# A change to a kernel

A Trainium2 kernel in raw Bass. Each change is traced through the code before it is run; then its result is given, and at the end why.

## The inputs

From the reference program:

~~~python
D_MODEL = 1024
BATCH = 1
SEQ = 1024
DEPTH = 1
GRID_W = 64
CTX_LEN = 256
HEAD_DIM = 64
N_Q_HEADS = 12
N_KV_HEADS = 4
Q_PER_KV = N_Q_HEADS // N_KV_HEADS
ATTN_WIDTH = N_Q_HEADS * HEAD_DIM
KV_WIDTH = N_KV_HEADS * HEAD_DIM
N_FOURIER_GROUPS = 4
FOURIER_GROUP_DIM = 64
FOURIER_WIDTH = N_FOURIER_GROUPS * FOURIER_GROUP_DIM
MIX_WIDTH = FOURIER_WIDTH + ATTN_WIDTH
IN_WIDTH = FOURIER_WIDTH + ATTN_WIDTH + 2 * KV_WIDTH
Q_BLOCK = 128
ROPE_BASE = 10000.0
N_EXPERTS = 16
EC_CAPACITY_FACTOR = 2
D_EXPERT = 2048
N_MOD = 6
NORM_EPS = 1e-6
kernel_name = "hymba_fnet_gqa_ec_moe_dit"
_drawn_inputs = setup_inputs
def setup_inputs(seed: int = 0) -> dict:
    key = jax.random.key(seed)
    ks = jax.random.split(key, 20)
    f32 = jnp.float32
    nrm = lambda k, shp, s: jax.random.normal(k, shp, f32) * s
    return {
        "x": nrm(ks[0], (BATCH, SEQ, D_MODEL), 1.0),
        "c": nrm(ks[1], (BATCH, D_MODEL), 1.0),
        "ctx": nrm(ks[2], (BATCH, CTX_LEN, D_MODEL), 1.0),
        "c_ctx": nrm(ks[3], (D_MODEL,), 1.0),
        "w_mod": nrm(ks[4], (DEPTH, D_MODEL, N_MOD * D_MODEL), 0.5 * D_MODEL ** -0.5),
        "b_mod": nrm(ks[5], (DEPTH, N_MOD * D_MODEL), 0.02),
        "norm_mix_g": 1.0 + nrm(ks[6], (DEPTH, D_MODEL), 0.1),
        "norm_ffn_g": 1.0 + nrm(ks[7], (DEPTH, D_MODEL), 0.1),
        "w_in": nrm(ks[8], (DEPTH, D_MODEL, IN_WIDTH), D_MODEL ** -0.5),
        "w_four": nrm(ks[9], (DEPTH, N_FOURIER_GROUPS, FOURIER_GROUP_DIM, FOURIER_GROUP_DIM), FOURIER_GROUP_DIM ** -0.5),
        "q_norm_g": 1.0 + nrm(ks[10], (DEPTH, HEAD_DIM), 0.1),
        "k_norm_g": 1.0 + nrm(ks[11], (DEPTH, HEAD_DIM), 0.1),
        "w_out": nrm(ks[12], (DEPTH, MIX_WIDTH, D_MODEL), MIX_WIDTH ** -0.5),
        "w_router": nrm(ks[13], (DEPTH, D_MODEL, N_EXPERTS), D_MODEL ** -0.5),
        "w_gate": nrm(ks[14], (DEPTH, N_EXPERTS, D_MODEL, D_EXPERT), D_MODEL ** -0.5),
        "w_up": nrm(ks[15], (DEPTH, N_EXPERTS, D_MODEL, D_EXPERT), D_MODEL ** -0.5),
        "w_down": nrm(ks[16], (DEPTH, N_EXPERTS, D_EXPERT, D_MODEL), D_EXPERT ** -0.5),
        "final_norm_g": 1.0 + nrm(ks[17], (D_MODEL,), 0.1),
    }
def setup_inputs(seed=0):
    import zlib
    import numpy as np
    out = dict(_drawn_inputs(seed))
    spreads = {}
    factors = {'ctx': 8.0,
     'c_ctx': 3.504,
     'b_mod': 4.156,
     'norm_mix_g': 4.409,
     'norm_ffn_g': 3.05,
     'q_norm_g': 8.0,
     'k_norm_g': 8.0}
    for name, (base, spread) in spreads.items():
        noise = np.random.default_rng([zlib.crc32(name.encode()), seed]).standard_normal(out[name].shape)
        drawn = base * np.exp(spread * noise) if base else spread * noise
        out[name] = __import__('jax').numpy.asarray(drawn.astype(out[name].dtype))
    for name, factor in factors.items():
        out[name] = (out[name] * factor).astype(out[name].dtype)
    return out
~~~

## The kernel

This version passes the check below. Parts that the changes do not touch are left out, as marked.

~~~python
from contextlib import ExitStack
import numpy as np
import concourse.bass as bass
from concourse import mybir
P = 128
# ... lines 6 to 11 stand in the diff
FG, FD = 4, 64
FW = FG * FD
QW, KW = NQ * HD, NKV * HD
IN = FW + QW + 2 * KW
QK = QW + KW
NH = NQ + NKV
E = 16
DE = 2048
CAP = 2 * N // E
GRID = 64
EPS = 1e-6
ROOT = float(D) ** 0.5
KD = D // P
TL, TC = N // P, L // P
TS = TL + TC
KEYS = N + L
HALF = N // 2
UC = 512
# ... lines 30 to 69 left out
def build(nc, a, out):
    ctx = ExitStack()
    def dram(name, shape, dt):
        return nc.dram_tensor(name, shape, dt, kind="Internal").ap()
    def sem(name):
        return ctx.enter_context(nc.semaphore(name))
    def sb(name, shape, dt=F32, where=ctx):
        return where.enter_context(nc.sbuf_tensor(name, shape, dt))
    x_d = a["x"].rearrange("b (t p) d -> (b t) p d", p=P)
    ctx_d = a["ctx"].rearrange("b (t p) d -> (b t) p d", p=P)
    out_d = out.rearrange("b (t p) d -> (b t) p d", p=P)
    out_rows = out.rearrange("b n d -> (b n) d")
    w_mod, w_in = a["w_mod"], a["w_in"]
    def row(v):
        return v.partition_broadcast(P)
    q_d = dram("q_scratch", [TL, NQ, HD, 2 * P], F32)
    mod_d = dram("mod_scratch", [4 * D], F32)
    h2_d = dram("h2_scratch", [N, D], F32)
    acc_d = dram("acc_scratch", [N, D], F32)
    with ctx:
        psum = ctx.enter_context(nc.psum_tensor("banks", [P, 8, 512], F32))
        ident = sb("ident", [P, P])
        ones = sb("ones", [P, P])
        G1, SH2, SC2, G2 = range(4)
        eps_c = sb("eps_c", [P, 2])
        K = ExitStack()
# ... lines 96 to 107 stand in the diff
def after(eng, sem_, v):
    if not (isinstance(v, int) and v <= 0):
        eng.wait_ge(sem_, v)
def nc_phase_a(nc, sem, a, psum, ident, ones, eps_c, ks, vs, f_tok, q_d, mod_d, x_d, ctx_d, w_mod, w_in):
    KB = 1024
    base = (nc.sbuf_base + 63) // 64 * 64
    def at(name, shape, dt, off):
        return nc.alloc_sbuf_tensor_at(name, shape, dt, offset=base + off)
    NCH = IN // UC
# ... lines 117 to 132 left out
    c_rows = at("a_c_rows", [2, 2 * D], F32, 144 * KB)
    acc = at("a_acc", [P, 2, UM], F32, 152 * KB)
    mrow = at("a_mrow", [1, 2 * UM], F32, 154 * KB)
    first_acc = [at(f"a_first{i}", [P, 2, UM], F32, o * KB) for i, o in enumerate((136, 138, 152))]
    small = 156 * KB
    g_qk = at("a_g_qk", [P, 2, HD], F32, small)
    vec = at("a_vec", [5 * KD, P], F32, small + 512)
    c_sig = at("a_c_sig", [P, KD, 2], F32, small + 1024)
    bg_col = at("a_bg_col", [P, 3 * KD], F32, small + 1088)
    mod_col = at("a_mod_col", [P, 2, 2, KD], F32, small + 1184)
    stat = at("a_stat", [P, 2, 4], F32, small + 1312)
    ss = at("a_ss", [P, 4, NH], F32, small + 1344)
# ... lines 145 to 150 stand in the diff
    ab = at("f_ab", [P, 2, 3, P], F32, 27 * KB)
    mid = at("f_mid", [P, 2], F32, 30 * KB)
    dft = at("f_dft", [P, 2, TH, HALF], F32, 64 * KB)
    pm = [at(f"f_pm{i}", [P, TH, FW], F32, (8 + 4 * i) * KB) for i in range(2)]
    AB = (4, 7)
    slot_at = (16, 24, 0, 8, 96, 104, 112, 120)
    slot = [at(f"a_slot{i}", [P, KD, UM], F32, o * KB) for i, o in enumerate(slot_at)]
    s = {n: sem("a_" + n) for n in (
        "ident_done", "small_in", "kv_tab", "rope_in", "vec_t", "silu_done", "c_row_done", "c_col_done", "cols_done", "unit_used",
# ... lines 160 to 166 stand in the diff
    ring_in = [sem(f"a_ring_in{i}") for i in range(RING)]
    NC_UNITS, NR_UNITS = 2 * D // UM, 4 * D // UM
    XT, PJ, QT, MB = 0, 2, 5, 7
    def lat(n):
# ... lines 171 to 177 left out
    with nc.Block() as block:
        @block.sync
        def _(sp):
# ... lines 181 to 184 left out
            for u in range(NC_UNITS):
                sp.dma_start(slot[u][:, :, :].rearrange("p k n -> p (k n)"), w_mod[u]).then_inc(unit_in[u], 16)
            for c in (1, 0, 2):
                sp.dma_start(w_raw[:, c, :, :].rearrange("p k n -> p (k n)"), w_in[c]).then_inc(w_raw_in[c], 16)
# ... lines 189 to 192 left out
            def load(i):
# ... lines 194 to 199 left out
                sp.dma_start(ring[i % RING][:, :, :], w_mod[u:u + 2, :, part].rearrange("u p n -> p u n")).then_inc(ring_in[i % RING], 16)
            def row_store(n):
                sp.wait_ge(s["row_ev"], n + 1)
                sp.dma_start(mod_d[n * 2 * UM:(n + 1) * 2 * UM].unsqueeze(0), mrow[:, :]).then_inc(s["row_out"], 16)
            def store(n):
                sp.wait_ge(s["qlo_done"], qt_count(n + 1))
                for par in range(2):
                    rows_ = slice(par * HD, (par + 1) * HD)
                    if lat(n):
                        sp.dma_start(q_d[n].rearrange("(j b) d n -> b d j n", b=2)[par],
                                     qst[rows_, 0:6, :, :].rearrange("p j a n -> p j (a n)").bitcast(F32)).then_inc(s["q_out"], 16)
                    for h in range(2):
                        sp.dma_start(ks[h * HD:(h + 1) * HD, par:NKV:2, n * P:(n + 1) * P].bitcast(F32), qst[rows_, 6:8, h, :].bitcast(F32)).then_inc(s["k_out"], 16)
            def tables():
# ... lines 214 to 217 left out
                sp.dma_start(chan[:, :, :], a["chan"].rearrange("a p n -> p a n")).then_inc(s["chan_in"], 16)
                sp.wait_ge(s["wf_zero"], 1)
                for g in range(FG):
                    h = g % 2
                    sp.dma_start(wf[h * FD:(h + 1) * FD, g // 2, h * FD:(h + 1) * FD], a["w_four"][0, g]).then_inc(s["wf_in"], 16)
            for n in range(TS + 2):
                if n == TL:
                    tables()
                for i in range(3) if n < TL else ():
                    load(4 * n + i)
                if 0 < n <= TL:
# ... lines 229 to 239 stand in the diff
            pool.memset(ones[:, :], 1.0)
            pool.memset(eps_c[:, 0:1], -0.5)
            pool.memset(eps_c[:, 1:2], EPS * D)
            pool.wait_ge(s["pool_order"], 1)
            pool.affine_select(out=ident[:, :], in_=ident[:, :], compare_op=ALU.not_equal, fill=1.0,
                               base=0, pattern=[[-1, P]], channel_multiplier=1).then_inc(s["ident_done"], 1)
            pool.memset(ss[:, 2, :], -0.5)
            pool.memset(ss[:, 3, :], EPS * HD).then_inc(s["eps_done"], 1)
            pool.wait_ge(s["eps_done"], 1)
            def rstd(n):
                st = stat[:, n % 2, :]
                pool.wait_ge(s["ss_done"], n + 1)
                pool.tensor_tensor(st[:, 1:2], st[:, 0:1], eps_c[:, 1:2], ALU.add).then_inc(s["mean_done"], 1)
                pool.wait_ge(s["mean_done"], n + 1)
                pool.tensor_tensor(st[:, 2:3], st[:, 1:2], eps_c[:, 0:1], ALU.pow).then_inc(s["rstd_done"], 1)
# ... lines 255 to 274 left out
        def _(act):
            def load_x(n):
                after(act, s["xT_done"], 2 * n)
                act.dma_start(xt[:, :], x_d[n] if lat(n) else ctx_d[n - TL]).then_inc(s["x_in"], 16)
# ... lines 279 to 297 left out
            def high(n):
                act.wait_ge(s["hf_done"], 2 * n + 2)
                act.activation(h_hi[n % 2][:, :, :], h_f[n % 2][:, :, :], ACT.Copy).then_inc(s["hh_done"], 1)
            def weights(c, half):
# ... lines 302 to 308 left out
                act.activation(w_hi[:, c, k, :], w_raw[:, c, k, :], ACT.Copy).then_inc(s["wh_done"], 1)
            def out1(n):
# ... lines 311 to 313 left out
                act.activation(prj[:, 256:768], psum[:, PJ + 1, :], ACT.Copy).then_inc(s["ev1"], 1)
            def out0(n):
                act.wait_ge(s["pj0"], n + 1)
                act.activation(f_tok[:, n, :], psum[:, PJ, 0:FW], ACT.Copy)
                act.activation(prj[:, 0:256], psum[:, PJ, FW:UC], ACT.Copy).then_inc(s["ev0"], 1)
            def out2(n):
# ... lines 320 to 324 left out
                act.activation(vs[:, n, :, 0, :], psum[:, PJ + 2, KW:2 * KW].rearrange("p (h d) -> p h d", d=HD), ACT.Copy).then_inc(s["ev2"], 1)
            def queries(n):
                after(act, s["k_out"], 64 * n)
                after(act, s["q_out"], 32 * min(n, TL))
                for b in range(0 if lat(n) else 1, 2):
                    c0 = 0 if lat(n) or b == 0 else 2 * P
                    act.wait_ge(s["qt_done"], qt_count(n) + (b + 1 if lat(n) else 1))
                    act.activation(qst[:, 4 * b + c0 // P:4 * b + 4, 0, :],
                                   psum[:, QT + b, c0:].rearrange("p (h n) -> p h n", n=P), ACT.Copy).then_inc(s["qhi_done"], 1)
            def row(n):
                act.wait_ge(s["row_mm"], n + 1)
                after(act, s["row_out"], 16 * n)
                act.activation(mrow[:, :], psum[0:1, MB, :], ACT.Copy).then_inc(s["row_ev"], 1)
            def spectra():
                for i in range(2):
                    for c in range(2):
                        act.wait_ge(s["g_mm"], 2 * i + c + 1)
# ... lines 342 to 352 stand in the diff
                           psum[:, 6, 0:2 * KD].rearrange("p (j k) -> p j k", k=KD), ACT.Silu).then_inc(s["silu_done"], 1)
            square(0)
            normal(0)
            for i, u in enumerate(ON_PE):
                act.wait_ge(s["unit_used"], i + 1)
                act.activation(c_rows[:, i * UM:(i + 1) * UM], psum[0:2, 2 + i % 2, 0:UM], ACT.Copy).then_inc(s["c_row_done"], 1)
# ... lines 359 to 371 left out
            for n in range(TS + 2):
# ... lines 373 to 384 left out
                if n + 1 < TS:
                    turn(n + 1, 0)
                if n < TS and lat(n):
                    out0(n)
                if n == TS:
                    spectra()
                if n + 1 < TS:
                    turn(n + 1, 1)
                    if n + 2 < TS:
                        load_x(n + 2)
# ... lines 395 to 401 stand in the diff
            def link(ins):
                order[0] += 1
                ins.then_inc(s["dve_order"], 1)
                dve.wait_ge(s["dve_order"], order[0])
            def hv(ap):
                return ap.rearrange("p (h d) -> p h d", d=HD)
# ... lines 408 to 414 left out
            def values(n):
                dve.wait_ge(s["ev2"], n + 1)
                dve.tensor_tensor(vs[:, n, :, 1, :], hv(psum[:, PJ + 2, KW:2 * KW]), vs[:, n, :, 0, :].bitcast(F32), ALU.subtract).then_inc(s["v_done"], 1)
            def scaled(n):
# ... lines 419 to 423 left out
                dve.tensor_tensor(hv(qkn[:, QW:QK]), hv(prj[:, QW:QK]),
                                  g_qk[:, 1, :].unsqueeze(1).broadcast_to([P, NKV, HD]), ALU.mult).then_inc(s["g_done"], 1)
# ... lines 426 to 450 left out
            def queries(n):
                for b in range(0 if lat(n) else 1, 2):
                    c0 = 0 if lat(n) or b == 0 else 2 * P
                    dve.wait_ge(s["qhi_done"], qt_count(n) + (b + 1 if lat(n) else 1))
                    j = slice(4 * b + c0 // P, 4 * b + 4)
                    dve.tensor_tensor(qst[:, j, 1, :], psum[:, QT + b, c0:].rearrange("p (h n) -> p h n", n=P),
                                      qst[:, j, 0, :].bitcast(F32), ALU.subtract).then_inc(s["qlo_done"], 1)
# ... lines 458 to 463 left out
            def first_unit(i, u):
                last = [None, None]
                dve.wait_ge(unit_in[u], 16)
                for k in range(KD):
                    for j in range(2):
# ... lines 469 to 471 left out
                        else:
                            order[0] += 1
                            ins.then_inc(s["dve_order"], 1)
                            last[j] = (s["dve_order"], order[0])
            last = [None, None]
            def modulation(n, half):
                if half == 0:
                    after(dve, s["row_mm"], n)
                for q in (2 * half, 2 * half + 1):
                    i = 4 * n + q
                    dve.wait_ge(ring_in[i % RING], 16 * (i // RING + 1))
                    for k in range(2):
                        for x in range(2):
# ... lines 485 to 489 left out
                            else:
                                order[0] += 1
                                ins.then_inc(s["dve_order"], 1)
                                last[x] = (s["dve_order"], order[0])
            def pairs():
                dve.wait_ge(s["pj1"], TL)
                dve.memset(gt[:, :, 1, 0:1], 0.0)
                dve.memset(wf[:, :, :], 0.0).then_inc(s["wf_zero"], 1)
                dve.wait_ge(s["ev0"], TL)
                dve.wait_ge(s["pj0"], TL)
                for b, op in ((0, ALU.add), (1, ALU.subtract)):
                    dve.tensor_tensor(pm[b][:, :, :], f_tok[:, 0:TH, :], f_tok[:, TH:TL, :], op).then_inc(s["pm_done"], 1)
            def kernels():
# ... lines 503 to 515 stand in the diff
            for i, u in enumerate(ON_DVE):
                first_unit(i, u)
            dve.wait_ge(s["c_col_done"], 1)
            cols = psum[:, 7, 0:4 * KD].rearrange("p (m k j) -> p m j k", k=KD, j=2)
# ... lines 520 to 534 left out
            for n in range(1, TS + 2):
# ... lines 536 to 539 left out
                if n >= 2:
                    queries(n - 2)
                if n <= TS:
# ... lines 543 to 545 left out
                if n == TS:
                    kernels()
                if n <= TS:
                    sums(n - 1)
                if n < TL:
                    modulation(n, 1)
                if n <= TS:
# ... lines 553 to 559 stand in the diff
            pe.wait_ge(s["small_in"], 16 * 4)
            pe.transpose(psum[:, 6, 0:5 * KD], vec[:, :], ident[0:5 * KD, 0:5 * KD]).then_inc(s["vec_t"], 1)
            pe.wait_ge(s["silu_done"], 1)
            def turn(n, half):
                pe.wait_ge(s["xn_done"], n + 1)
                after(pe, s["hf_done"], 2 * (n - 1) + half + 1 if n > 0 else 0)
                for k in range(4 * half, 4 * half + 4):
                    i = pe.transpose(psum[:, XT + half, k % 4 * P:(k % 4 + 1) * P], xt[:, k * P:(k + 1) * P], ident[:, :])
# ... lines 568 to 581 left out
            def queries(n):
                pe.wait_ge(s["rope_done"], n + 1)
                after(pe, s["qlo_done"], qt_count(n))
                if n == 0:
                    pe.wait_ge(s["silu_done"], 1)
                    pe.wait_ge(s["cols_done"], 2)
                for b in range(0 if lat(n) else 1, 2):
                    for k in range(0 if lat(n) else 2, 4):
                        i = pe.transpose(psum[:, QT + b, k * P:(k + 1) * P], qkn[:, (4 * b + k) * P:(4 * b + k + 1) * P], ident[:, :])
                    i.then_inc(s["qt_done"], 1)
            def row(n):
# ... lines 593 to 597 left out
                pe.matmul(psum[0:1, MB, :], ones[:, 0:1], acc[:, :, :].rearrange("p a n -> p (a n)"), start=True, stop=True).then_inc(s["row_mm"], 1)
            def spectrum(i, c):
                for b in range(2):
                    pe.wait_ge(s["pm_done"], b + 1)
                    for t in range(TH):
                        if c == 0 and b == 0 and t % 2 == 0:
                            pe.wait_ge(dft_in[2 * i + t // 2], 16)
                        m = pe.matmul(psum[:, 2 * c + i, b * HB:(b + 1) * HB], pm[b][:, t, c * P:(c + 1) * P],
                                      dft[:, i, t, b * HB:(b + 1) * HB], start=(t == 0), stop=(t == TH - 1))
                m.then_inc(s["g_mm"], 1)
            def kernels():
                pe.wait_ge(s["chan_in"], 16)
                pe.wait_ge(s["wf_in"], 16 * FG)
                pe.wait_ge(s["v_done"], TS)
                pe.wait_ge(s["row_ev"], TL)
                for c in range(2):
# ... lines 614 to 629 stand in the diff
                    turn(0, 1)
                pe.wait_ge(unit_in[u], 16)
                after(pe, s["c_row_done"], i - 1)
                for k in range(KD):
                    m = pe.matmul(psum[0:2, 2 + i % 2, 0:UM], c_sig[:, k, :], slot[u][:, k, :], start=(k == 0), stop=(k == KD - 1))
                m.then_inc(s["unit_used"], 1)
            for i, u in enumerate(ON_DVE):
                pe.wait_ge(s["first_used"], i + 1)
                for h in range(2):
                    for j in range(2):
                        b = 2 * u + h
                        pe.matmul(psum[:, 7, 2 * b + j:2 * b + j + 1], first_acc[i][:, j, h * P:(h + 1) * P], ones[:, 0:1], start=True, stop=True)
# ... lines 642 to 647 left out
            for n in range(TS):
# ... lines 649 to 663 left out
                if n >= 1:
                    queries(n - 1)
            pe.wait_ge(s["hf_done"], 2 * TS)
            for i in range(2):
                for c in range(2):
                    if i == 0 and c == 1:
                        kernels()
                    if i == 0:
                        after(pe, s["ev0"], TL)
                    else:
# ... lines 674 to 689 stand in the diff
    rbc = sb("rbc", [P, REP * P], F32, B)
# ... lines 691 to 701 stand in the diff
    h2t = sb("h2t", [P, KD, P], F32, B)
    st2 = sb("st2", [P, 4], F32, B)
    lg = sb("lg", [P, 4, E], F32, B)
    s = {n: sem("b_" + n) for n in (
# ... lines 706 to 712 stand in the diff
    NS = NCH * NQ
    KT = TS
    NT = KT * NKV
    PTB, OB, MB = 4, 6, 7
# ... lines 717 to 720 left out
    def misc(t, j):
        return j if isinstance(t, int) and t == 0 else MISC0 + 10 * (t - 1) + j
# ... lines 723 to 742 left out
        return {sl: sl // 3 - 2 for sl in (0, 3, 6, 9) if (prev if sl < 6 else cur)}
    def items(i, prev, cur):
        g = i // 3 - 1
        if (g < 0 and not prev) or (g >= 0 and not cur):
# ... lines 747 to 752 stand in the diff
        return (t, i - 1) if cur else None
    with nc.Block() as block:
        @block.sync
# ... lines 756 to 768 stand in the diff
                sp.dma_start(dst, v.partition_broadcast(P)).then_inc(s["rows_in"], 16)
            sp.dma_start(wrt[:, :, :], a["w_router"][0].rearrange("(k p) e -> p k e", p=P)).then_inc(s["w_in"], 16)
            wo = a["w_out"][0]
            for g in range(NKV):
                half = (g % 2) * HD
                sp.dma_start(wout[half:half + HD, 3 * (g // 2):3 * (g // 2) + REP, :],
                             wo[FW + g * REP * HD:FW + (g + 1) * REP * HD, :].rearrange("(r p) n -> p r n", p=HD)).then_inc(s["w_in"], 16)
            sp.dma_start(wout[:, 6:8, :], wo[0:FW, :].rearrange("(k p) n -> p k n", p=P)).then_inc(s["w_in"], 16)
            def step(t, prev, cur):
                if cur and prev:
                    queries(t)
                if prev:
                    if isinstance(t, int) and t == 1:
                        sp.wait_ge(s["rows_done"], 1)
                    after(sp, s["x2_done"], (t - 1) * 2)
                    sp.dma_start(xr[:, :], x_d[t - 1]).then_inc(s["x_in"], 16)
# ... lines 785 to 790 left out
            sp.wait_ge(s["h2_out"], 16 * TL)
        @block.gpsimd
        def _(pool):
            def step(t, prev, cur):
# ... lines 795 to 800 stand in the diff
                    if i in fl:
                        G = 4 * t + fl[i]
                        par, g = fl[i] % 2, fl[i] % 4
                        h = slice(par * HD, (par + 1) * HD)
                        pool.wait_ge(s["osum_done"], G + 1)
                        pool.wait_ge(s["misc_free"], misc(t, use[f"R{i}"]) + 1)
                        pool.tensor_tensor(mix[h, 3 * (g // 2):3 * (g // 2) + REP, :].rearrange("p r n -> p (r n)"),
                                           osum[h, :], rbc[h, :], ALU.mult).then_inc(s["mix_done"], 1)
                        pool.wait_ge(s["mix_done"], G + 1)
                    if prev and cur and i == 8:
                        pool.wait_ge(s["h2a"], t)
                        pool.tensor_tensor(h2[:, :], h2[:, :], rows[:, SH2, :], ALU.add).then_inc(s["h2b"], 1)
                    if i % REP == 0 and behind(t, i, prev, cur):
# ... lines 814 to 816 left out
                        if f"R{REP * g}" in of_tile:
                            pool.wait_ge(s["misc_mm"], misc(tb, of_tile[f"R{REP * g}"]) + 1)
                        pool.wait_ge(s["rden_done"], NKV * tb + g + 1)
                        pool.tensor_tensor(diag[g % 2][:, :, :], ident[:, :].unsqueeze(1).broadcast_to([P, REP, P]),
                                           rden[:, REP * g:REP * g + REP].unsqueeze(2).broadcast_to([P, REP, P]), ALU.mult).then_inc(s["diag_done"], 1)
                    if prev and i == 6:
                        pool.wait_ge(s["ss_done"], t)
                        pool.tensor_tensor(st2[:, 1:2], st2[:, 0:1], eps_c[:, 1:2], ALU.add).then_inc(s["mean"], 1)
                        pool.wait_ge(s["mean"], t)
                        pool.tensor_tensor(st2[:, 2:3], st2[:, 1:2], eps_c[:, 0:1], ALU.pow).then_inc(s["rstd_done"], 1)
            pool.memset(cand[:, :], 0.0).then_inc(s["cand_zero"], 1)
            pool.wait_ge(s["rows_in"], 16 * 6)
            for i, tmp in ((G1, h2[:, :]), (SH2, junk2[:, :]), (SC2, h2t[:, :, :].rearrange("p k n -> p (k n)")), (G2, xr[:, :])):
                pool.tensor_tensor(rows[:, i, :], rows[:, i, :], tmp, ALU.add).then_inc(s["bias_done"], 1)
            pool.wait_ge(s["bias_done"], 4)
            pool.tensor_scalar(rows[:, SC2, :], rows[:, SC2, :], 1.0, ROOT, ALU.add, ALU.mult).then_inc(s["scale_done"], 1)
            pool.wait_ge(s["scale_done"], 1)
            pool.tensor_tensor(rows[:, SC2, :], rows[:, SC2, :], x2[:, :], ALU.mult).then_inc(s["rows_done"], 1)
            schedule(step, pool)
        @block.scalar
        def _(act):
            def step(t, prev, cur):
                use = use_numbers(prev, cur)
                fl = flushes(prev, cur)
                for i in range(NQ):
                    its = items(i, prev, cur)
                    ex = behind(t, i, prev, cur)
                    for c in range(NCH + 1):
                        if ex and c < NCH:
                            tb, h = ex
                            lo, hi = CH[c]
                            if c == 0:
                                act.wait_ge(s["nb_done"], NQ * tb + h + 1)
# ... lines 850 to 854 left out
                        if c == 0 and i in fl:
# ... lines 856 to 858 left out
                            if fl[i] % 2 == 0:
                                act.activation(oth[0:HD, :], psum[HD:P, OB, 0:REP * P], ACT.Copy).then_inc(s["oth_done"], 1)
                            else:
                                act.activation(oth[HD:P, :], psum[0:HD, OB, 0:REP * P], ACT.Copy).then_inc(s["oth_done"], 1)
                        if c < len(its):
                            k = its[c]
                            n = NT * t + k
                            act.wait_ge(s["t_done"], n + 1)
# ... lines 867 to 872 stand in the diff
                            act.activation(rbc[:, :], psum[:, MB, 0:REP * P], ACT.Copy).then_inc(s["misc_free"], 1)
                    if prev and i == 8:
                        act.wait_ge(s["misc_mm"], misc(t, use["HT0"]) + 1)
                        after(act, s["neg_done"], t - 1)
                        act.activation(h2t[:, 0:4, :].rearrange("p k n -> p (k n)"), psum[:, bank_of("HT0", cur), :], ACT.Copy).then_inc(s["misc_free"], 1)
                    if prev and i == 9:
                        act.wait_ge(s["misc_mm"], misc(t, use["HT1"]) + 1)
                        act.activation(h2t[:, 4:8, :].rearrange("p k n -> p (k n)"), psum[:, bank_of("HT1", cur), :], ACT.Copy).then_inc(s["misc_free"], 1)
                    if not cur and i == 4:
                        act.wait_ge(s["cand_zero"], 1)
                        act.wait_ge(s["misc_free"], misc(t, 0))
                        act.activation(cand[0:E, :], aff[:, 0:HALF], ACT.Copy).then_inc(s["cand_done"], 1)
                        act.activation(cand[H2:EH, 0:HALF - P], aff[:, HALF:N - P], ACT.Copy).then_inc(s["cand_done"], 1)
# ... lines 886 to 893 left out
                    if prev and i == 11:
                        act.wait_ge(s["misc_mm"], misc(t, use["AF"]) + 1)
                        if cur:
                            act.activation(aff[:, bass.ds((t - 1) * P, P)], psum[0:E, MB, 0:P], ACT.Copy).then_inc(s["misc_free"], 1)
                        else:
                            act.activation(cand[H2:EH, HALF - P:HALF], psum[0:E, MB, 0:P], ACT.Copy).then_inc(s["misc_free"], 1)
            schedule(step, act)
        @block.vector
        def _(dve):
            def step(t, prev, cur):
# ... lines 904 to 908 left out
                def chain(ins):
                    count[0] += 1
                    ins.then_inc(s["dve_order"], 1)
                    dve.wait_ge(s["dve_order"], base + count[0])
                for i in range(NQ):
                    its = items(i, prev, cur)
                    for c in range(NCH + 1):
                        if cur and c < NCH:
                            lo, hi = CH[c]
                            dve.wait_ge(s["s_done"], NS * t + NCH * i + c + 1)
# ... lines 919 to 923 left out
                        if c < len(its):
                            k = its[c]
                            dve.wait_ge(s["hi_done"], NT * t + k + 1)
                            dve.tensor_tensor(ptl[:, k % 4, :], psum[:, PTB + k % 2, 0:REP * P], pth[:, k % 4, :].bitcast(F32),
                                              ALU.subtract).then_inc(s["lo_done"], 1)
                        if c == 0 and i in fl:
                            G = 4 * t + fl[i]
                            par = fl[i] % 2
                            h = slice(par * HD, (par + 1) * HD)
# ... lines 933 to 938 stand in the diff
                        hs = slice(REP * g, REP * g + REP)
                        dve.wait_ge(s["exp_done"], NS * tb + NCH * (h + 1))
                        ins = dve.tensor_reduce(den[:, hs, 3], den[:, hs, 0:3], AX, ALU.add)
                        if not (isinstance(tb, int) and tb == 0):
                            dve.wait_ge(s["diag_done"], NKV * (tb - 1) + g + 1)
                        ins.then_inc(s["op_sum"], 1)
                        dve.wait_ge(s["op_sum"], NKV * tb + g + 1)
                        dve.reciprocal(rden[:, hs], den[:, hs, 3]).then_inc(s["rden_done"], 1)
                    if prev and i in (4, 5):
# ... lines 948 to 950 left out
                        if j == 0:
                            if isinstance(t, int) and t == 1:
                                dve.wait_ge(s["rows_done"], 1)
# ... lines 954 to 956 left out
                        dve.tensor_tensor(x2[:, c], psum[:, bank_of(f"OP{j}", cur), :], rows[:, G1, c], ALU.mult).then_inc(s["misc_free"], 1)
                        dve.wait_ge(s["misc_free"], misc(t, use[f"OP{j}"]) + 1)
                        dve.tensor_tensor(x2[:, c], x2[:, c], xr[:, c], ALU.add).then_inc(s["x2_done"], 1)
                    if prev and i == 7:
                        dve.wait_ge(s["rstd_done"], t)
                        after(dve, s["h2_out"], 16 * (t - 1))
                        if not cur:
                            for c in (slice(0, 512), slice(512, D)):
                                chain(dve.scalar_tensor_tensor(out=h2[:, c], in0=x2[:, c], scalar=st2[:, 2:3], in1=rows[:, SC2, c],
                                                               op0=ALU.mult, op1=ALU.mult))
                                dve.tensor_tensor(h2[:, c], h2[:, c], rows[:, SH2, c], ALU.add).then_inc(s["h2b"], 1)
# ... lines 968 to 980 left out
        def _(pe):
            def step(t, prev, cur):
                use = use_numbers(prev, cur)
                fl = flushes(prev, cur)
                def times(k):
# ... lines 986 to 992 left out
                    ins = pe.matmul(psum[:, OB, 0:REP * P], v, ptl[:, k % 4, :], start=False, stop=(kt == KT - 1))
# ... lines 994 to 996 left out
                def out_part(j, ks_, first, last):
                    for k in ks_:
                        ins = pe.matmul(psum[:, bank_of(f"OP{j}", cur), :], mix[:, k, :], wout[:, k, j * 512:(j + 1) * 512],
                                        start=(first and k == ks_[0]), stop=(last and k == ks_[-1]))
                    return ins
                for i in range(NQ):
                    its = items(i, prev, cur)
                    for c in range(NCH + 1):
# ... lines 1005 to 1012 stand in the diff
                            pe.matmul(o, qt[:, i, 0, :], ks[:, i // 3, lo:hi], start=True, stop=False)
                            pe.matmul(o, qt[:, i, 1, :], ks[:, i // 3, lo:hi], start=False, stop=True).then_inc(s["s_done"], 1)
                        if c == 0 and i in fl:
                            k0 = KT * (fl[i] + 1)
                            times(k0 - 2)
                            times(k0 - 1)
                        if c < len(its):
# ... lines 1020 to 1025 stand in the diff
                                pe.wait_ge(s["lo_done"], n - 1)
                            for r in range(REP):
                                ins = pe.transpose(psum[:, PTB + k % 2, r * P:(r + 1) * P],
                                                   pr[(g % 2) * 3 + r][:, kt * P:(kt + 1) * P], ident[:, :])
# ... lines 1030 to 1035 stand in the diff
                                if isinstance(t, int) and t == 1 and j == 0:
                                    pe.wait_ge(s["w_in"], 16 * 6)
                                pe.wait_ge(s["mix_done"], 4 * t)
                                pe.wait_ge(s["ymix_done"], t)
                                misc_free(f"OP{j}")
                            ins = out_part(j, (2 * c, 2 * c + 1), c == 0, c == NCH)
                            if c == NCH:
# ... lines 1043 to 1052 left out
                    if not cur and i in (0, 1):
                        pe.wait_ge(s["exp_done"], NS * TL)
# ... lines 1055 to 1072 left out
                    if prev and i == 11:
                        misc_free("AF")
                        pe.transpose(psum[0:E, MB, 0:P], lg[:, 0, :], ident[:, :]).then_inc(s["misc_mm"], 1)
            schedule(step, pe)
    B.close()
def nc_phase_m(nc, ctx, sem, sb, a, psum, ident, rows, cand, eps_c, h2_d, acc_d, out_d, out_rows, unit_in):
# ... lines 1079 to 1110 left out
    s = {n: sem("m_" + n) for n in (
# ... lines 1112 to 1114 left out
    raw_in = [[sem(f"raw_in{w}{c}") for c in range(2)] for w in range(3)]
    xa_in = unit_in
    xa_out = sem("xa_out")
    Y, HB, XB = 4, 6, 7
# ... lines 1119 to 1128 left out
    with nc.Block() as block:
# ... lines 1130 to 1159 left out
        def _(pool):
# ... lines 1161 to 1177 left out
            def scatter(e):
# ... lines 1179 to 1182 left out
                pool.wait_ge(s["y_done"], e + 1)
# ... lines 1184 to 1202 left out
            for t in range(TL + 1):
                pool.wait_ge(s["a_done"], t + 1)
                pool.tensor_tensor(fst[:, t, 1:2], fst[:, t, 0:1], eps_c[:, 1:2], ALU.add).then_inc(s["mean"], 1)
                pool.wait_ge(s["mean"], t + 1)
                pool.tensor_tensor(fst[:, t, 2:3], fst[:, t, 1:2], eps_c[:, 0:1], ALU.pow).then_inc(s["rstd"], 1)
# ... lines 1208 to 1214 left out
        def _(act):
            def x_part(e, par, half):
# ... lines 1217 to 1219 left out
                act.activation(x_hi[par][:, 4 * half:4 * half + 4, :].rearrange("p k n -> p (k n)"), psum[:, bank, :], ACT.Copy).then_inc(s["x_a"], 1)
            def split(e, j, which, c):
# ... lines 1222 to 1224 left out
                act.activation(w_hi[which][c][:, :], raw[which][c][:, :], ACT.Copy).then_inc(s["hi_done"], 1)
# ... lines 1226 to 1230 left out
            def turn(e, j):
# ... lines 1232 to 1234 left out
                act.activation(h_hi[:, :, :].rearrange("p k n -> p (k n)"), psum[:, HB, :], ACT.Copy).then_inc(s["ht_done"], 1)
            def split_down(e, j):
                st = NJ * e + j
                for k in range(NK):
# ... lines 1239 to 1241 left out
                    act.activation(d_hi[k][:, :], raw[2][k // 2][:, k % 2 * D:(k % 2 + 1) * D], ACT.Copy).then_inc(s["d_hi_done"], 1)
# ... lines 1243 to 1270 left out
        def _(dve):
            for r in range(CAP // 8):
                v = slice(8 * r, 8 * r + 8)
                dve.max(top[:, v], cand[:, :]).then_inc(s["top_order"], 1)
                dve.wait_ge(s["top_order"], 2 * r + 1)
                dve.max_index(topi[:, v], top[:, v], cand[:, :])
                dve.match_replace(cand[:, :], top[:, v], cand[:, :], -1.0).then_inc(s["top_order"], 1)
# ... lines 1278 to 1320 left out
            def result(e):
# ... lines 1322 to 1324 left out
                dve.scalar_tensor_tensor(out=ysc[:, :], in0=psum[:, Y:Y + 2, :].rearrange("p a n -> p (a n)"), scalar=gate_s[:, 0:1],
                                         in1=rows[:, G2, :], op0=ALU.mult, op1=ALU.mult).then_inc(s["y_done"], 1)
# ... lines 1327 to 1363 left out
            dve.wait_ge(s["y_done"], E)
# ... lines 1365 to 1370 left out
        def _(pe):
            pe.wait_ge(s["top_done"], 1)
            for b, src in enumerate((top, topf, rtop, rtopf)):
                pe.transpose(psum[:, b, 0:EH], src[:, :], ident[0:EH, 0:EH]).then_inc(s["top_t"], 1)
# ... lines 1375 to 1456 left out
~~~

## The check

Each version is built for the chip and then run in the instruction-level simulator with its race detector on. The run must end, and the outputs must be finite and agree with the reference within bounds. A version can fail by a data race, a semaphore race, a deadlock, NaN or inf, wrong values, a read of memory that it has not written, or a refusal by the build. The simulator fills memory that was never written with NaN and refuses most reads of bytes that still belong to an earlier tile. The race detector takes semaphore waits and drains, with what follows from them, as order. Queue order serves between TensorE's matmuls and transposes, except in the row-tile case below; on another engine it does not order a compute instruction's write after an earlier compute instruction's read, whatever the distance. It also counts as data races, when nothing orders them, two engines on one PSUM bank and 32-partition quadrant, reads included; two matmuls from different row tiles of one tiling mode into one bank and quadrant; and two Pool instructions in which different Q7 cores both read or both write the same 16 partitions, the cores being counted from each operand's start partition. A wait on an engine's compute instruction covers its earlier compute instructions. Most reads of SBUF or PSUM bytes last written under another tensor's name are refused, padding included.

## Change 1, to the kernel above

~~~diff
--- before.py
+++ after.py
@@ -6,6 +6,7 @@
 D = 1024
 N = 1024
 L = 256
+QT_AT = 52288
 HD = 64
 NQ, NKV = 12, 4
 REP = NQ // NKV
@@ -96,12 +97,12 @@
         ks = sb("ks", [P, NKV, KEYS], F32R, K)
         vs = sb("vs", [P, TS, NKV, 2, HD], F32R, K)
         f_tok = sb("f_tok", [P, TL, FW], F32, K)
-        unit_in, y_t = nc_phase_a(nc, sem, a, psum, ident, ones, eps_c, ks, vs, f_tok, q_d, mod_d, x_d, ctx_d, w_mod, w_in)
+        unit_in, qt, spectra, from_a = nc_phase_a(nc, sem, a, psum, ident, ones, eps_c, ks, vs, f_tok, q_d, mod_d, x_d, ctx_d, w_mod, w_in)
         sb("y_hold", [P, 2 * N + 16], F32, K)
         rows = ctx.enter_context(nc.sbuf_tensor("rows", [P, 4, D], F32, side="right"))
         aff = ctx.enter_context(nc.sbuf_tensor("aff", [E, N], F32, side="right"))
         cand = ctx.enter_context(nc.sbuf_tensor("cand", [EH, N // 2], F32, side="right"))
-        nc_phase_b(nc, ctx, sem, sb, a, K, psum, ident, ones, rows, aff, cand, eps_c, ks, vs, y_t,
+        nc_phase_b(nc, ctx, sem, sb, a, K, psum, ident, ones, rows, aff, cand, eps_c, ks, vs, qt, spectra, from_a,
                    q_d, mod_d, h2_d, acc_d, x_d)
         K.close()
         nc_phase_m(nc, ctx, sem, sb, a, psum, ident, rows, cand, eps_c, h2_d, acc_d, out_d, out_rows, unit_in)
@@ -145,6 +146,7 @@
     bm_col, g_col = bg_col[:, 0:2 * KD], bg_col[:, 2 * KD:3 * KD]
     TH, HB = TL // 2, HALF // 2
     y_t = at("y_t", [P, 2, N], F32, 0)
+    qt = at("qt", [P, NQ, 2, P], F32R, QT_AT)
     gt = at("f_gt", [P, 2, 2, HALF], F32, 16 * KB)
     chan = at("f_chan", [P, 3, P], F32, 24 * KB)
     wf = at("f_wf", [P, 2, P], F32, 26 * KB)
@@ -160,7 +162,7 @@
         "wh_done", "wl_done", "x_in", "ss_done", "mean_done", "rstd_done", "xn_done", "xT_done", "hf_done", "hh_done", "hl_done",
         "pj0", "pj1", "pj2", "ev0", "ev1", "ev2", "sq_done", "v_done", "g_done", "ss16_done", "eps_done", "rstd16_done", "rope_done",
         "qt_done", "qhi_done", "qlo_done", "q_out", "k_out", "mod_used", "row_mm", "row_ev", "row_out", "first_used",
-        "dve_order", "pool_order", "wf_zero", "chan_in", "wf_in", "pm_done", "ab_mm", "ab_done", "g_mm", "gt_done", "mid_done", "y_mm", "y_done")}
+        "dve_order", "pool_order", "wf_zero", "chan_in", "wf_in", "pm_done", "ab_mm", "ab_done", "g_mm", "gt_done", "mid_done", "q0_in")}
     dft_in = [sem(f"f_dft_in{i}") for i in range(4)]
     unit_in = [sem(f"a_unit_in{i}") for i in range(8)]
     w_raw_in = [sem(f"a_w_raw_in{i}") for i in range(NCH)]
@@ -229,11 +231,18 @@
                     row_store(n - 1)
                 if n >= 2:
                     store(n - 2)
+                if n == TL + 1:
+                    sp.wait_ge(s["k_out"], 64 * TL)
+                    sp.wait_ge(s["q_out"], 32 * TL)
+                    sp.wait_ge(s["pj0"], TL)
+                    for g in range(NKV):
+                        for r in range(2):
+                            sp.dma_start(qt[r * HD:(r + 1) * HD, REP * g:REP * (g + 1), :, :].rearrange("p h a n -> p h (a n)").bitcast(F32),
+                                         q_d[0][REP * g:REP * (g + 1)].rearrange("h d n -> d h n")).then_inc(s["q0_in"], 16)
                 if n < TL:
                     load(4 * n + 3)
             sp.wait_ge(s["row_out"], 16 * TL)
-            sp.wait_ge(s["q_out"], 32 * TL)
-            sp.wait_ge(s["k_out"], 64 * TS)
+            sp.wait_ge(s["q0_in"], 16 * 2 * NKV)
         @block.gpsimd
         def _(pool):
             pool.memset(ident[:, :], 0.0).then_inc(s["pool_order"], 1)
@@ -342,11 +351,6 @@
                         act.activation(gt[:, c, i, i:HALF], psum[:, 2 * c + i, i:HALF], ACT.Copy).then_inc(s["gt_done"], 1)
                         if i == 1:
                             act.activation(mid[:, c:c + 1], psum[:, 2 * c + 1, 0:1], ACT.Copy).then_inc(s["mid_done"], 1)
-            def mixed():
-                for c in range(2):
-                    act.wait_ge(s["y_mm"], 3 * c + 1)
-                    act.activation(y_t[:, c, 0:HALF].rearrange("p (j b) -> p b j", b=2),
-                                   psum[:, 2 * c, :].rearrange("p (b j) -> p b j", b=2), ACT.Copy).then_inc(s["y_done"], 1)
             load_x(0)
             act.wait_ge(s["vec_t"], 1)
             act.activation(c_sig[:, :, :].rearrange("p k j -> p j k"),
@@ -395,7 +399,6 @@
                     high(n + 1)
                 if n + 2 < TS:
                     square(n + 2)
-            mixed()
         @block.vector
         def _(dve):
             order = [0]
@@ -503,13 +506,6 @@
                 for c in range(2):
                     dve.wait_ge(s["ab_mm"], c + 1)
                     dve.tensor_copy(ab[:, c, :, :].rearrange("p a n -> p (a n)"), psum[:, AB[c], 0:3 * P]).then_inc(s["ab_done"], 1)
-            def mixed():
-                for c in range(2):
-                    dve.wait_ge(s["y_mm"], 3 * c + 2)
-                    dve.tensor_copy(y_t[:, c, N - 2:HALF:-2], psum[:, AB[c], 1:HB])
-                    dve.tensor_copy(y_t[:, c, N - 1:HALF:-2], psum[:, AB[c], HB:HALF]).then_inc(s["y_done"], 1)
-                    dve.wait_ge(s["y_mm"], 3 * c + 3)
-                    dve.tensor_copy(y_t[:, c, HALF:HALF + 1], psum[:, 2 * c + 1, 384:385]).then_inc(s["y_done"], 1)
             dve.wait_ge(s["silu_done"], 1)
             link(dve.tensor_copy(bg_col[:, :], psum[:, 6, 2 * KD:5 * KD]))
             link(dve.tensor_scalar(g_col, g_col, ROOT, None, ALU.mult))
@@ -553,7 +549,6 @@
                     rotate(n - 1)
                 if n + 1 < TS:
                     low(n + 1)
-            mixed()
         @block.tensor
         def _(pe):
             pe.wait_ge(s["ident_done"], 1)
@@ -614,16 +609,6 @@
                     for j in range(3):
                         m = pe.matmul(psum[:, AB[c], j * P:(j + 1) * P], chan[:, j, :], wf[:, c, :], start=True, stop=True)
                     m.then_inc(s["ab_mm"], 1)
-            def mixed():
-                pe.wait_ge(s["ab_done"], 2)
-                for c in range(2):
-                    pe.wait_ge(s["gt_done"], 3 + c)
-                    pe.matmul(psum[:, 2 * c, :], ab[:, c, 0, :], gt[:, c, 0, :], start=True, stop=False)
-                    pe.matmul(psum[:, 2 * c, :], ab[:, c, 1, :], gt[:, c, 1, :], start=False, stop=True).then_inc(s["y_mm"], 1)
-                    pe.matmul(psum[:, AB[c], 1:HALF], ab[:, c, 0, :], gt[:, c, 0, 1:HALF], start=True, stop=False)
-                    pe.matmul(psum[:, AB[c], 1:HALF], ab[:, c, 2, :], gt[:, c, 1, 1:HALF], start=False, stop=True).then_inc(s["y_mm"], 1)
-                    pe.wait_ge(s["mid_done"], c + 1)
-                    pe.matmul(psum[:, 2 * c + 1, 384:385], ab[:, c, 0, :], mid[:, c:c + 1], start=True, stop=True).then_inc(s["y_mm"], 1)
             for i, u in enumerate(ON_PE):
                 if i == 1:
                     turn(0, 0)
@@ -674,16 +659,13 @@
                         after(pe, s["ev1"], TL)
                     spectrum(i, c)
             queries(TS - 1)
-            mixed()
-    return unit_in, y_t
-def nc_phase_b(nc, ctx, sem, sb, a, K, psum, ident, ones, rows, aff, cand, eps_c, ks, vs, y_t,
+    return unit_in, qt, (y_t, gt, ab, mid), (s["k_out"], s["ab_done"], s["gt_done"], s["mid_done"])
+def nc_phase_b(nc, ctx, sem, sb, a, K, psum, ident, ones, rows, aff, cand, eps_c, ks, vs, qt, spectra, from_a,
                q_d, mod_d, h2_d, acc_d, x_d):
     G1, SH2, SC2, G2 = range(4)
     B = ExitStack()
-    wout = sb("wout", [P, KD, D], F32, B)
-    wrt = sb("wrt", [P, KD, E], F32, B)
-    qt = sb("qt", [P, NQ, 2, P], F32R, B)
-    pr = [sb(f"pr{i}", [P, KEYS], F32, B) for i in range(6)]
+    y_t, gt, ab, mid = spectra
+    k_out, ab_done, gt_done, mid_done = from_a
     pth = sb("pth", [P, 4, REP * P], F32R, B)
     ptl = sb("ptl", [P, 4, REP * P], F32R, B)
     diag = [sb(f"diag{i}", [P, REP, P], F32, B) for i in range(2)]
@@ -691,11 +673,16 @@
     oth = sb("oth", [P, REP * P], F32, B)
     osum = sb("osum", [P, REP * P], F32, B)
     mix = sb("mix", [P, KD, P], F32, B)
+    wrt = sb("wrt", [P, KD, E], F32, B)
+    pr = [sb(f"pr{i}", [P, KEYS], F32, B) for i in range(3)]
+    xr = sb("xr", [P, D], F32, B)
+    sb("qt_hold", [P, NQ, 2, P], F32R, B)
+    pr += [sb(f"pr{i}", [P, KEYS], F32, B) for i in range(3, 6)]
+    wout = sb("wout", [P, KD, D], F32, B)
     mx = sb("mx", [P, NQ, 4], F32, B)
     nb = sb("nb", [P, NQ], F32, B)
     den = sb("den", [P, NQ, 4], F32, B)
     rden = sb("rden", [P, NQ], F32, B)
-    xr = sb("xr", [P, D], F32, B)
     x2 = sb("x2", [P, D], F32, B)
     h2 = sb("h2", [P, D], F32, B)
     junk2 = sb("junk2", [P, D], F32, B)
@@ -706,7 +693,7 @@
         "w_in", "s_done", "nb_done", "exp_done", "t_done", "hi_done", "lo_done", "pv_done", "osum_done",
         "rden_done", "diag_done", "misc_mm", "misc_free", "oth_done", "mix_done", "ymix_done", "x_in",
         "x2_done", "ss_done", "rstd_done", "mean", "h2a", "h2b", "h2_out", "x2_out", "neg_done", "lexp",
-        "dve_order", "op_sum", "rows_in", "bias_done", "scale_done", "rows_done", "cand_zero", "cand_done")}
+        "dve_order", "op_sum", "rows_in", "bias_done", "scale_done", "rows_done", "cand_zero", "cand_done", "y_mm", "y_done")}
     q_in = [sem(f"b_q_in{g}") for g in range(NKV)]
     CH = [(0, 512), (512, 1024), (1024, KEYS)]
     NCH = len(CH)
@@ -747,6 +734,10 @@
             return []
         lo, hi = ((0, 4), (4, 7), (7, 10))[i % 3]
         return [KT * g + k for k in range(lo, hi)]
+    MIXED = {(0, 3): 0, (1, 1): 1, (1, 3): 2, (2, 1): 3}
+    HB = HALF // 2
+    def mixed(t, i, c):
+        return MIXED.get((i, c)) if isinstance(t, int) and t == 0 else None
     def behind(t, i, prev, cur):
         if i == 0:
             return (t - 1, NQ - 1) if prev else None
@@ -756,13 +747,12 @@
         def _(sp):
             def queries(t):
                 for g in range(NKV):
-                    if not (isinstance(t, int) and t == 0):
-                        sp.wait_ge(s["s_done"], NS * (t - 1) + NCH * REP * (g + 1))
+                    sp.wait_ge(s["s_done"], NS * (t - 1) + NCH * REP * (g + 1))
                     src = q_d[t][REP * g:REP * (g + 1)].rearrange("h d n -> d h n")
                     for r in range(2):
                         sp.dma_start(qt[r * HD:(r + 1) * HD, REP * g:REP * (g + 1), :, :].rearrange("p h a n -> p h (a n)").bitcast(F32),
                                      src).then_inc(q_in[g], 16)
-            queries(0)
+            sp.wait_ge(k_out, 64 * TS)
             sp.dma_start(rows[:, :, :].rearrange("p a d -> p (a d)"), mod_d.partition_broadcast(P)).then_inc(s["rows_in"], 16)
             for dst, v in ((h2[:, :], a["b_mod"][0][2 * D:3 * D]), (junk2[:, :], a["b_mod"][0][3 * D:4 * D]), (h2t[:, :, :].rearrange("p k n -> p (k n)"), a["b_mod"][0][4 * D:5 * D]),
                            (xr[:, :], a["b_mod"][0][5 * D:6 * D]), (x2[:, :], a["norm_ffn_g"][0])):
@@ -795,6 +785,8 @@
                 use = use_numbers(prev, cur)
                 fl = flushes(prev, cur)
                 if prev:
+                    if isinstance(t, int) and t == 1:
+                        pool.wait_ge(s["y_done"], 4)
                     after(pool, s["x2_done"], 2 * (t - 1))
                     pool.tensor_copy(mix[:, 6:8, :], y_t[:, :, bass.ds((t - 1) * P, P)]).then_inc(s["ymix_done"], 1)
                 for i in range(NQ):
@@ -867,6 +859,11 @@
                             if not (isinstance(t, int) and t == 0 and k < 4):
                                 act.wait_ge(s["pv_done"], n - 3)
                             act.activation(pth[:, k % 4, :], psum[:, PTB + k % 2, 0:REP * P], ACT.Copy).then_inc(s["hi_done"], 1)
+                        if mixed(t, i, c) in (0, 2):
+                            j = mixed(t, i, c) // 2
+                            act.wait_ge(s["y_mm"], 2 * j + 1)
+                            act.activation(y_t[:, j, 0:HALF].rearrange("p (j b) -> p b j", b=2),
+                                           psum[:, 4 + 2 * j, :].rearrange("p (b j) -> p b j", b=2), ACT.Copy).then_inc(s["y_done"], 1)
                         if c == 0 and i in fl:
                             act.wait_ge(s["misc_mm"], misc(t, use[f"R{i}"]) + 1)
                             after(act, s["mix_done"], G)
@@ -933,6 +930,12 @@
                             dve.wait_ge(s["oth_done"], G + 1)
                             after(dve, s["mix_done"], G)
                             dve.tensor_tensor(osum[h, :], psum[h, OB, 0:REP * P], oth[h, :], ALU.add).then_inc(s["osum_done"], 1)
+                        if mixed(t, i, c) in (1, 3):
+                            j = mixed(t, i, c) // 2
+                            dve.wait_ge(s["y_mm"], 2 * j + 2)
+                            dve.tensor_copy(y_t[:, j, N - 2:HALF:-2], psum[:, 5 + 2 * j, 1:HB])
+                            dve.tensor_copy(y_t[:, j, N - 1:HALF:-2], psum[:, 5 + 2 * j, HB:HALF])
+                            dve.tensor_copy(y_t[:, j, HALF:HALF + 1], psum[:, 5 + 2 * j, 0:1]).then_inc(s["y_done"], 1)
                     if i % REP == 0 and behind(t, i, prev, cur):
                         tb, h = behind(t, i, prev, cur)
                         g = h // REP
@@ -1005,8 +1008,10 @@
                         if cur and c < NCH:
                             lo, hi = CH[c]
                             n = NCH * i + c
-                            if c == 0 and i % REP == 0:
-                                pe.wait_ge(q_in[i // REP], 32 * (t + 1))
+                            if c == 0 and i % REP == 0 and not (isinstance(t, int) and t == 0):
+                                pe.wait_ge(q_in[i // REP], 32 * t)
+                            if isinstance(t, int) and t == 0 and n == 2:
+                                pe.wait_ge(k_out, 64 * TS)
                             if not (isinstance(t, int) and t == 0 and n < 4):
                                 pe.wait_ge(s["exp_done"], NS * t + n - 3)
                             o = psum[:, n % 4, 0:hi - lo]
@@ -1020,6 +1025,8 @@
                             k = its[c]
                             n = NT * t + k
                             g, kt = k // KT, k % KT
+                            if isinstance(t, int) and t == 0 and k == 0:
+                                pe.wait_ge(s["y_done"], 4)
                             if kt in (0, 4, 8):
                                 pe.wait_ge(s["exp_done"], 9 * (4 * t + g) + 7 + kt // 4)
                             if not (isinstance(t, int) and t == 0 and k < 2):
@@ -1030,6 +1037,19 @@
                             ins.then_inc(s["t_done"], 1)
                             if kt >= 2:
                                 times(k - 2)
+                        if mixed(t, i, c) is not None:
+                            j, upper = mixed(t, i, c) // 2, mixed(t, i, c) % 2
+                            if (i, c) == (0, 3):
+                                pe.wait_ge(ab_done, 2)
+                                pe.wait_ge(gt_done, 4)
+                                pe.wait_ge(mid_done, 2)
+                            if not upper:
+                                pe.matmul(psum[:, 4 + 2 * j, :], ab[:, j, 0, :], gt[:, j, 0, :], start=True, stop=False)
+                                pe.matmul(psum[:, 4 + 2 * j, :], ab[:, j, 1, :], gt[:, j, 1, :], start=False, stop=True).then_inc(s["y_mm"], 1)
+                            else:
+                                pe.matmul(psum[:, 5 + 2 * j, 1:HALF], ab[:, j, 0, :], gt[:, j, 0, 1:HALF], start=True, stop=False)
+                                pe.matmul(psum[:, 5 + 2 * j, 1:HALF], ab[:, j, 2, :], gt[:, j, 1, 1:HALF], start=False, stop=True)
+                                pe.matmul(psum[:, 5 + 2 * j, 0:1], ab[:, j, 0, :], mid[:, j:j + 1], start=True, stop=True).then_inc(s["y_mm"], 1)
                         if prev and cur and i in (4, 5):
                             j = i - 4
                             if c == 0:
~~~

### Trace

1. The hunks, in order.
- Hunk 1 adds `QT_AT = 52288`. Hunk 2 makes phase A return `qt, spectra, from_a`.
- Hunk 3 places `qt` (12*2*128*4 = 12288 bytes) at `base + QT_AT`. Hunk 4 drops `y_mm`, `y_done` from A and adds `q0_in`.
- Hunk 5 (SP) loads `q_d[0]` into `qt` at `n == TL + 1` and replaces the final waits.
- Hunks 6 to 12 drop `mixed` from ACT, DVE and PE in A.
- Hunks 13 and 14 reorder the B tensors, with `qt_hold` over `qt`.
- Hunk 15 adds `y_mm`, `y_done` to B; hunk 16 adds `MIXED`.
- Hunk 17 removes `queries(0)` and makes SP wait on `k_out`.
- The rest put `mixed` into step t=0 of B: Pool waits `y_done`, ACT and DVE evacuate banks 4 to 7, PE multiplies and its `q_in` counts move.

2. The SP load of `qt`. At n = TL+1 = 9, `store(7)` has just been issued. Each latent store gives `k_out` 4*16 = 64 and `q_out` 32. So `64 * TL` and `32 * TL` are everything issued so far on those semaphores, and every byte of `q_d` has landed before the read. `q0_in` gets 4*2*16 = 128, and the final wait is `16 * 2 * NKV` = 128. This closes.

3. What held bytes 52288..64576 of A before? The lines that place `w_hi` and its neighbours are left out. The visible reuse fits a layout with `w_hi` at 0 and `w_lo` at 48 KiB, 16 KiB per chunk: `gt` at 16 KiB waits `pj1`, `pm` at 8 KiB waits `pj0`. Then `qt` lies in chunk 0 of `w_lo`, and `sp.wait_ge(s["pj0"], TL)` covers PE's last read, since only latent tiles use chunk 0. `dft` starts at 65536, above 64576. The unseen addresses are not settled further.

4. Removed end waits. `q_out` was waited in full at n = 9. `k_out` may now be pending for context tile 9 when B begins. PE in B reads `ks` columns 0:512 and 512:1024 at n = 0, 1, all latent and covered by `64 * TL` before the end of A. At n == 2 it reads 1024:1280 after `pe.wait_ge(k_out, 64 * TS)`. Keys close.

5. The same pending DMAs read `qst`. Which B writes could land there first? SP's loads follow its own `k_out` wait. ACT's exponentials wait `nb_done`, which needs chunk 2 of the head, hence n = 2 on PE. DVE's row maxima for n = 0, 1 into `mx` may come earlier; `mx` sits near 112704. The place of `qst` is left out, so this is not decided by printed lines.

6. B addresses relative to the start s0 of `y_hold`.
- `y_hold` 8256, `pth` to 14400, `ptl` to 20544, `diag` to 23616, `rbc` to 25152, `oth` to 26688, `osum` to 28224.
- `mix` to 32320, `wrt` to 32832, `pr0..2` to 48192, `xr` to 52288.
- `qt_hold` then runs 52288..64576, which is `QT_AT` exactly. `pr3..5` go to 79936, `wout` to 112704.

7. Does rounding break this? `base` is `(nc.sbuf_base + 63) // 64 * 64`. If s0 is not a multiple of 64, `qt` ends up to 63 bytes inside `pr3`, since `qt_hold` has no slack while `y_hold` has 64 bytes. The last columns of head 11 would then be overwritten by the exponentials of head 3 before PE reads them, and the read refused. The sizes before s0 are 512, 512, 8, 20480, 20480 and 8192; only `eps_c` is not a multiple of 64. The allocator's alignment and its first address are not printed, and the Trainium skill does not say. This remains the principal risk.

8. Live spectra in B: `gt` 16384..24576, `ab` 27648..30720, `mid` to 30728. They lie under `ptl`, `diag`, `rbc`, `oth`, `osum`, `mix`. `pth` and `ptl` need `t_done`, and PE waits `y_done` 4 before the first transpose at k = 0. Flush buffers come later still. `wrt` begins at 32320, clear of `mid`.

9. `diag[0]` is written at i = 3, t = 0, perhaps without `y_done`. It needs `rden_done`, from `exp_done` 9, from `s_done` 9, which is n = 8 at (2,2). PE issues the last mixed matmuls at (2,1), before that; PSUM and TensorE pages state that matmuls complete in program order, and the wait covers earlier ones. Ordered.

10. PSUM. Mixed uses banks 4, 5 (j=0) and 6, 7 (j=1); scores use 0..3. At t = 0, `items` is empty for i < 3, so PTB, OB and MB are untouched until `y_done` 4. In an upper bank, columns 1:512 start and accumulate, then column 0 uses `start=True`. The Trainium skill's PSUM page says that clears bits over the bank, not data, and no accumulation follows there. The result stands.

11. Counts. `y_mm` becomes 1 at (0,3), 2 at (1,1), 3 at (1,3), 4 at (2,1). ACT waits 1 and 3; DVE waits 2 and 4. `y_done` totals 4, and both users wait for 4.

12. Can it lock? ACT at i = 0 has no exponential, waits `y_mm` 1; PE reaches (0,3) with n = 0..2 free. PE n = 4 waits `exp_done` 1, given by ACT at i = 1, c = 0. DVE at (1,1) waits `s_done` 5, then `y_mm` 2, from the same PE trip. PE n = 7 waits `exp_done` 4, ACT at i = 2 after `nb_done` 2, which DVE reaches after (1,1). ACT's `y_mm` 3 at (1,3) needs n = 5, whose `exp_done` 2 came at (1,1). No cycle.

13. Shapes. `N - 2:HALF:-2` is 1022..514, 255 elements, against `1:HB` 255. `N - 1:HALF:-2` is 256 against 256. Column 512 is separate. ACT fills 0:512. All of `y_t` is written under its own name before Pool reads at t = 1.

14. `q_in`. At t = 1, SP issues two DMAs per group, 32, and PE waits `32 * t` = 32. SP's `s_done` wait is now unconditional, called only when `prev`. Consistent.

15. Weighing. No visible line gives a certain failure. The riskiest access is PE's read of `qt` across phases. Its load is closed by `sp.wait_ge(s["q0_in"], 16 * 2 * NKV)`, and its place by the sum 52288, provided s0 is 64-aligned. If not, a refused read at head 11 comes first; a race of `mx` with `qst` is the lesser possibility. The forecast is a pass.

Verdict before the run: it passes the check (chance of passing: 66 in 100).

### Result

The version read memory that it had not written, or went out of bounds.

~~~text
RuntimeError: Attempt to read data for sbuf tensor qt_81 (id: 44) accessed memory that's potentially conflicting with
  - pr3 (line 78, 
~~~

## Trying a fix

Step 7 found this: `qt` is the tensor read and `pr3` the conflicting neighbour, so `base` evidently rounds up past s0 and the tail of `qt` leaves `qt_hold`. The numbers 81 and 44 label `qt`; line 78 follows `pr3`, where the message is cut.

~~~diff
--- before.py
+++ after.py
@@ -677,5 +677,5 @@
     pr = [sb(f"pr{i}", [P, KEYS], F32, B) for i in range(3)]
     xr = sb("xr", [P, D], F32, B)
-    sb("qt_hold", [P, NQ, 2, P], F32R, B)
+    sb("qt_hold", [P, NQ * 2 * P + 16], F32, B)
     pr += [sb(f"pr{i}", [P, KEYS], F32, B) for i in range(3, 6)]
     wout = sb("wout", [P, KD, D], F32, B)
~~~

Sixteen more fp32 elements make `qt_hold` 12352 bytes, enough for any rounding up to 63 bytes, as `y_hold` already allows. `qt` still starts at or after the end of `xr`. The later B tensors move up 64 bytes; their printed sizes leave room below the right-side tensors. A race of early B writes with the pending `qst` reads could still show, since the place of `qst` is not printed. Chance of passing: 80 in 100.

The patched version passed the check.

The run confirms that the missing slack was the fault, and the check showed no second one; the patched version was not run on a chip. The patch cures the overlap rather than quieting the check, adds no order and gives up 64 bytes per partition. It keeps the whole change. Rounding the placement of the B tensors to 64 bytes would serve too. The size of the rounding was not printed.

## Why change 1 failed

The deciding rule is the check's: most reads of bytes last written under another tensor's name are refused, and PE's read of `qt` was one of these. Head 11's last low-part values in `qt[:, 11, 1, :]` are the likely bytes, after ACT has written head 3's exponentials.

A chip would be harmed too (not run): by the code's addresses, exponentials replace query values, and later `qt` loads overwrite the start of `pr3`.

Before the change, `qt` was an ordinary allocated tensor in B.

The trace in hindsight. Step 7 held the fault: "`qt` ends up to 63 bytes inside `pr3`, since `qt_hold` has no slack while `y_hold` has 64 bytes." Step 15 then passed the version "provided s0 is 64-aligned", which nothing printed supported. Printed code pointed the other way: `base` rounds up, `sb("y_hold", [P, 2 * N + 16], F32, K)` has 64 bytes to spare, and `eps_c` is the one earlier size not a multiple of 64.

Step 6 called the match with `QT_AT` exact while comparing an offset from s0 with one from `base`; the equal start together with the equal size of 12288 bytes left no room for rounding, and the patch changes only the size.

Step 3 leaned on a guessed layout of left-out lines, though it said the addresses were unsettled. Step 5 left a possible race of `mx` with `qst` open, and did not name Pool's `pool.memset(cand[:, :], 0.0)`, before which the block has no wait. The patched version keeps the same order and passed the race detector: no sign of such a race in the simulator, though that settles nothing about a chip.

Two slips had no bearing on the result. Step 1 misnumbers the later hunks: 6 to 11 drop `mixed` from A, 11 and 12 reorder the B tensors, 13 adds the semaphores, 14 adds `MIXED` and 15 removes `queries(0)`. Step 8 lists `oth`, but `oth` runs 25152..26688 and so lies between `gt` and `ab`.

To carry over. When a tensor placed at a rounded-up base is covered by a placeholder packed from the unrounded base, check that each such placeholder has slack for the largest rounding, unless the two bases are known to agree; equal start offsets from the two origins and equal sizes together show there is none.
